# A change to a kernel

A Trainium2 kernel in raw Bass. Each change is traced through the code before it is run; then its result is given, and at the end why.

## The inputs

From the reference program:

~~~python
D_MODEL = 1024
BATCH = 1
SEQ = 256
DEPTH = 2
N_MIXERS = 2
N_A = (DEPTH + 1) // N_MIXERS
N_B = DEPTH // N_MIXERS
S5_WIDTH = D_MODEL
S5_GROUP = 16
S5_GROUPS = S5_WIDTH // S5_GROUP
S5_STATE = 64
S5_CHUNK = 128
S5_DT_MIN = 1e-3
S5_DT_MAX = 1e-1
N_HEADS = 8
HEAD_DIM = D_MODEL // N_HEADS
ATTN_WIDTH = N_HEADS * HEAD_DIM
MOBA_BLOCK = 256
MOBA_TOPK = 3
Q_BLOCK = 128
ROPE_THETA = 500000.0
ROT_DIM = HEAD_DIM // 4
D_FF = 2816
MACARON_WEIGHT = 0.5
EPS = 1e-6
GRID_W = 64
HEAD_DIM_2 = 64
ROPE_THETA_2 = 10000.0
NEG_INF = -1e30
A_HEADS = 8
A_KV_HEADS = 2
B_HEADS = 8
B_BRANCHES = ((128, 1), (512, 4), (2048, 16))
NUM_BUCKETS = 32
REL_MAX_DISTANCE = 1024
C_HEADS = 16
C_Q_RANK = 256
C_KV_RANK = 128
C_NOPE_DIM = 64
C_ROPE_DIM = 32
C_V_DIM = 64
D_FF_2 = 4 * D_MODEL
A_Q_W = A_HEADS * HEAD_DIM_2
A_KV_W = A_KV_HEADS * HEAD_DIM_2
B_W = B_HEADS * HEAD_DIM_2
AB_IN_W = A_Q_W + 2 * A_KV_W + 3 * B_W
AB_OUT_IN = A_Q_W + B_W
C_QK_DIM = C_NOPE_DIM + C_ROPE_DIM
def setup_inputs(seed=0):
    out = dict(first_inputs(seed))
    for name, value in second_inputs(seed + 1).items():
        if name != "x":
            out[name + "_2"] = value
    return out
def setup_inputs(seed=0):
    import zlib
    import numpy as np
    out = dict(_drawn_inputs(seed))
    spreads = {}
    factors = {'ffn_norm': 3.06,
     'mix_norm': 4.856,
     's5_a_re': 8.0,
     'moba_q_norm': 8.0,
     'moba_k_norm': 8.0,
     'norm_mix_g_2': 7.587,
     'norm_mlp_g_2': 2.716,
     'a_q_norm_g_2': 8.0,
     'a_k_norm_g_2': 8.0,
     'rel_bias_2': 3.854,
     'c_q_norm_g_2': 8.0,
     'c_kv_norm_g_2': 8.0,
     'final_norm_g_2': 2.713}
    for name, (base, spread) in spreads.items():
        noise = np.random.default_rng([zlib.crc32(name.encode()), seed]).standard_normal(out[name].shape)
        drawn = base * np.exp(spread * noise) if base else spread * noise
        out[name] = __import__('jax').numpy.asarray(drawn.astype(out[name].dtype))
    for name, factor in factors.items():
        out[name] = (out[name] * factor).astype(out[name].dtype)
    return out
~~~

## The kernel

This version passes the check below. Parts that the changes do not touch are left out, as marked.

~~~python
from contextlib import ExitStack
import numpy as np
import concourse.bass as bass
from concourse import mybir
ALU = mybir.AluOpType
ACT = mybir.ActivationFunctionType
AX = mybir.AxisListType
F32 = mybir.dt.float32
F32R = mybir.dt.float32r
BF16 = mybir.dt.bfloat16
P = 128
T = 256
# ... lines 13 to 30 left out
FIRST = {}
# ... lines 32 to 55 left out
def build(nc, wstream, xT, params, tgain, s5b, s5c, causal, onehot, logn, relb, out, scratch,
# ... lines 57 to 72 left out
    with ctx:
# ... lines 74 to 250 left out
        def evacuated(st, c):
            if c["v"]:
                return S(st + "_evac"), sum(x["v"] is not None for x in TOK[st][:c["q"] + 1])
            return S(st + "_tk"), 2 * c["n_dst"] + 2
        def normed_upto(st, c):
            return sum(TT * x["norm"][0] for x in TOK[st][:c["q"] + 1] if x["norm"])
        def token_major(k):
            return k < len(STAGES) and STAGES[k][0] in TOK
        def roots_upto(k):
            return sum(not token_major(n) for n in range(k + 1))
        @block.sync
        def _(sp):
            def load(n, i, slot):
                if i is not None or n >= NSLOT:
                    sp.wait_ge(S("wlo_ready"), at_iter(n - NSLOT + 1, NSLOT, i))
                src = wstream[n] if i is None else wstream[bass.ds(i * NSLOT + n, 1)].rearrange("o p c -> (o p) c")
                sp.dma_start(raw[:, slot, :], src).then_inc(S(f"raw_landed{slot}"), 16)
            def load_half(n, half):
                c = slice(half * CH // 2, (half + 1) * CH // 2)
                sp.dma_start(raw[:, n, c], wstream[n][:, c])\
                    .then_inc(S(f"half_landed{n}" if half == 0 else f"raw_landed{n}"), 16)
            def load_x(b):
                t = slice(2 * b, 2 * b + 2)
                sp.dma_start(h[:, t, :], xT.rearrange("(k p) t -> p k t", p=P)[:, t, :]).then_inc(S(f"x_loaded{b}"), 16)
            load_half(0, 0)
            sp.dma_start(par[:, 0:C_SD], params[:, 0:C_SD]).then_inc(S("gains_loaded"), 16)
            load_x(0)
            load_x(1)
            load_half(0, 1)
            load_x(2)
            load_x(3)
            load_half(1, 0)
            load_half(1, 1)
            sp.dma_start(par[:, C_SD:C_END], params[:, C_SD:C_END]).then_inc(S("par_loaded"), 16)
            load(2, None, 2)
            F5 = FIRST["s5"]
            with sp.Fori(0, F5 // NSLOT) as i:
                for n in range(NSLOT):
                    load(NSLOT + n, i, n)
            def one(n):
                load(n, None, n % NSLOT)
            def store_u(q):
                sp.wait_ge(S("s5_u"), q + 1)
                for x in range(2):
                    sp.dma_start(turned_u[x, 2 * q:2 * q + 2].rearrange("j i c e t -> (c e) (j i) t"),
                                 sq[64 * x:64 * x + 64, 2 * q:2 * q + 2, :].rearrange("p j (i t) -> p (j i) t", i=NPH))\
                        .then_inc(S("s5_ustored"), 16)
            def load_u(q):
                sp.wait_ge(S("s5_ustored"), 32 * (q + 1))
                for x in range(2):
                    sp.dma_start(uP[64 * x:64 * x + 64, 2 * q:2 * q + 2, :, :].rearrange("p j e t -> p j (e t)"),
                                 turned_u[x, 2 * q:2 * q + 2].rearrange("j i c e t -> (i c) j (e t)"))\
                        .then_inc(S("s5_uturned"), 16)
            def store_k():
                sp.wait_ge(S("s5_kc"), 2)
                for r in range(4):
                    sp.dma_start(turned_k[:, :, :, r, :].rearrange("g c j n -> (g c) j n"),
                                 us[32 * r:32 * r + 32, :, :].rearrange("p m (j n) -> p (m j) n", n=64))\
                        .then_inc(S("s5_kstored"), 16)
            def load_k():
                sp.wait_ge(S("s5_kstored"), 64)
                sp.wait_ge(S("s5_kcleared"), 1)
                for g in range(2):
                    for l in range(NPH):
                        row = 64 * g + 16 * l
                        sp.dma_start(Kp[row:row + 16, :, 16 * l:64],
                                     turned_k[g].rearrange("c j r n -> c (j r) n")[:, :, 0:64 - 16 * l])\
                            .then_inc(S("s5_kturned"), 16)
            def turn_y(j):
                sp.wait_ge(S("s5_g"), j + 1)
                sp.dma_start(turned_y[j].rearrange("x m c e t -> (x m c) (e t)"), gs[:, j % 2, :])\
                    .then_inc(S("s5_ystored"), 16)
                sp.wait_ge(S("s5_ystored"), 16 * (j + 1))
                for x in range(2):
                    sp.dma_start(sq[64 * x:64 * x + 64, j, :].rearrange("p (m t) -> p m t", m=NPH),
                                 turned_y[j, x].rearrange("m c e t -> (c e) m t")).then_inc(S("s5_yturned"), 16)
            one(F5 + 3)
            one(F5 + 4)
            sp.wait_ge(S("hidden_lo_ready"), FFN_IT)
            sp.dma_start(gs[:, 0, 0:KT * 16], params[:, C_DD:C_ALL]).then_inc(S("dd_loaded"), 16)
# ... lines 331 to 339 stand in the diff
            store_u(2)
            load_u(2)
# ... lines 342 to 350 stand in the diff
                for n in range(NSLOT):
                    load(NSLOT + n, i, n)
            sp.wait_ge(S("wlo_ready"), N_CHUNKS - NSLOT + 1)
            sp.dma_start(raw[:, N_CHUNKS % NSLOT, :], wstream[0]).then_inc(S(f"raw_landed{N_CHUNKS % NSLOT}"), 16)
            for pairs in ((0, 2), (2, 3), (3, 4)):
                t = slice(2 * pairs[0], 2 * pairs[1])
                sp.wait_ge(S("out_ready"), pairs[1])
                sp.dma_start(out.rearrange("(k p) t -> p k t", p=P)[:, t, :], h[:, t, :]).then_inc(S("out_stored"), 16)
            sp.wait_ge(S("out_stored"), 48)
        @block.gpsimd
        def _(pool):
            n_chain = [0]
            def chain(ins):
                n_chain[0] += 1
                ins.then_inc(S("pool_chain"), 1)
                pool.wait_ge(S("pool_chain"), n_chain[0])
            def norm_scale(k):
                for b in range(4):
                    pool.wait_ge(S("squared"), 4 * k + b + 1)
                    if b:
                        chain(pool.tensor_tensor(sq[:, 0:2, :], sq[:, 0:2, :], sq[:, 2 * b:2 * b + 2, :], ALU.add))
                    else:
                        chain(pool.tensor_tensor(sq[:, 0, :], sq[:, 0, :], power[:, 2:3].to_broadcast([P, T]), ALU.add))
                pool.tensor_tensor(sq[:, 0, :], sq[:, 0, :], sq[:, 1, :], ALU.add).then_inc(S("ss_summed"), 1)
                if token_major(k):
                    pool.wait_ge(S("ms_copied"), [n for n in range(k + 1) if token_major(n)].index(k) + 1)
                    pool.tensor_tensor(rtok[:, :], rtok[:, :], power[:, 0:1].to_broadcast([P, TT]), ALU.pow)\
                        .then_inc(S("rtok_ready"), 1)
            def token_rows(st):
                rows = [c for c in TOK[st] if c["dst"]]
                def roots(c):
                    b = c["n_dst"] % NROW
                    hn, w, _g = c["norm"]
                    pool.wait_ge(S(st + "_sq"), c["n_norm"] + 1)
                    ms = tred[b][:, :, 0:hn]
                    chain(pool.tensor_scalar(ms, ms, 1.0 / w, EPS, ALU.mult, ALU.add))
                    pool.tensor_tensor(trr[b][:, :, 0:hn], ms,
                                       power[:, 0:1].unsqueeze(2).to_broadcast([P, TT, hn]), ALU.pow)\
                        .then_inc(S(st + "_root"), 1)
                def turn_pairs(c):
                    b = c["n_dst"] % NROW
                    c0, hn, w, table, half = c["rope"]
                    pool.wait_ge(S(st + "_normed"), normed_upto(st, c))
                    cos, sin = rope(table, half)
                    x = tk[b][:, :, c0:c0 + hn * w].rearrange("p t (h d) -> p t h d", h=hn)
                    rope_steps(pool, chain, x, tsq[b][:, :, :].rearrange("p t c -> p (t c)"), cos, sin, half)
                    if c["dup"]:
                        for t in range(TT):
                            chain(pool.tensor_copy(
                                tsq[b][:, t, :].rearrange("p (v e d) -> p v e d", v=2, e=2),
                                tk[b][:, t, 0:128].rearrange("p (v d) -> p v d", v=2).unsqueeze(2)
                                .to_broadcast([P, 2, 2, 64])))
                    if c["dst"][0] == "ckv":
                        chain(pool.memset(krp[:, :, 0:64], 0.0))
                        chain(pool.tensor_copy(krp[:, :, 64:96], tk[b][:, :, 128:160]))
                    pool.nop().then_inc(S(st + "_roped"), 1)
                for n, c in enumerate(rows):
                    follows_norm = n > 0 and rows[n - 1]["norm"]
                    if c["norm"] and not follows_norm:
                        roots(c)
                    if n + 1 < len(rows) and c["norm"] and rows[n + 1]["norm"]:
                        roots(rows[n + 1])
                    if c["rope"]:
                        turn_pairs(c)
            def normalise(st):
                for s in range(len(HEADS[st])):
                    b = s % 2
                    pool.wait_ge(S(st + "_exp"), 2 * s + 2)
                    chain(pool.tensor_tensor(rinv[b][:, :], rs[b][:, :], power[:, 1:2].to_broadcast([P, TT]), ALU.pow))
                    pool.tensor_tensor(pm[b][:, :, :], pm[b][:, :, :],
                                       rinv[b][:, :].unsqueeze(2).to_broadcast([P, TT, T]), ALU.mult)\
                        .then_inc(S(st + "_pn"), 1)
            pool.memset(ones[:, :], 1.0 / D).then_inc(S("ones_set"), 1)
            pool.memset(zrow[:, :], 0.0).then_inc(S("ones_set"), 1)
            pool.memset(power[:, 2:3], EPS * D / P)
            pool.memset(power[:, 1:2], -1.0)
            chain(pool.memset(power[:, 0:1], -0.5))
            chain(pool.memset(LBp[:, :, :, :], 0.0))
            chain(pool.memset(m4[:, :, 0:1], 0.0))
            norm_scale(0)
# ... lines 431 to 941 left out
        def _(act):
            def split_hi(n, i=None):
                slot = n % NSLOT
                act.wait_ge(S(f"raw_landed{slot}"), at_iter(16 * (n // NSLOT + 1), 16 * BODY // NSLOT, i))
                if i is not None or n >= NSLOT:
                    act.wait_ge(S("w_used"), at_iter(n - NSLOT + 1, BODY, i))
                act.copy(whi[:, slot, :], raw[:, slot, :]).then_inc(S("whi_ready"), 1)
# ... lines 949 to 964 left out
            def out_projection(st, F):
                for q in range(3):
                    split_hi(F + q + 2)
                x_high(NORM_OF[st] + 1, before_last=lambda: split_hi(F + 5))
# ... lines 969 to 988 left out
                act.copy(m4[:, :, 1:NC], Q["mag2"].unsqueeze(2).to_broadcast([P, NP_S5, NC - 1])).then_inc(S("s5_m4"), 1)
                act.wait_ge(S("s5_bbar"), 1)
                for r in range(2):
                    for g in range(2):
                        rows = slice(64 * g, 64 * g + 64)
                        act.copy(LBp[rows, r, :, 16 * g:16 * g + 16], LB[rows, r, :, 3, :]).then_inc(S("s5_spread"), 1)
            def ffn(st):
                F = FIRST[st]
                if F:
                    split_hi(F + 2)
                    root(NORM_OF[st])
                    split_hi(F + 3)
                else:
                    root(0)
                silu(st, 0, None)
                split_hi(F + 4)
                hidden(st, 0, None, 0, 2, None)
                if F == 0:
                    first_c()
                def body(i, after=None):
                    for u in range(2):
                        c = F + 2 + 3 * u
                        if u or i is not None:
                            split_hi(c + 2, i)
                        split_hi(c + 3, i)
                        silu(st, 1 + u, i)
                        hidden(st, 1 + u, i, (1 + u) % 2, 2, F + 3 * (1 + u) - 2)
                        split_hi(c + 4, i)
                        if after and u == 0:
                            after()
                body(None)
                last = (FFN_IT - 1) // 2 - 1
                with act.Fori(1, last + (1 if F else 0)) as i:
                    body(i)
                if F == 0:
                    body(last, after=spread)
                split_hi(F + 3 * FFN_IT + 1)
                x_high(NORM_OF[st] + 1, squares_after="all" if st == "ffn1" else "before")
            def mlp(st):
                F = FIRST[st]
                split_hi(F + 2)
                root(NORM_OF[st])
                hidden(st, 0, None, 0, 3, None)
                with act.Fori(0, (MLP_IT - 1) // 3) as i:
                    for u in range(3):
                        c = F + 1 + 2 * u
                        split_hi(c + 2, i)
                        hidden(st, 1 + u, i, (1 + u) % 3, 3, F + 2 * (1 + u) - 4)
                        split_hi(c + 3, i)
                if st != "mlp1":
                    split_hi(F + 2 * MLP_IT + 1)
                    x_high(NORM_OF[st] + 1)
            def s5():
                F, k = FIRST["s5"], NORM_OF["s5"]
                def copy_B(f):
                    act.wait_ge(S("s5_bT"), f + 1)
                    act.copy(BT[:, f // 4, 8 * (f % 4):8 * (f % 4) + 8, :], ps[:, f % 4, :].rearrange("p (a b) -> p a b", a=8))\
                        .then_inc(S("s5_bt"), 1)
                def gelu(j):
                    act.wait_ge(S("s5_y"), j + 1)
                    if j >= 2:
                        act.wait_ge(S("s5_ystored"), 16 * (j - 1))
                    act.activation(gs[:, j % 2, :], ps[:, 4 + j % 2, 0:T], ACT.Gelu_apprx_tanh).then_inc(S("s5_g"), 1)
                def gelu_high(j):
                    act.wait_ge(S("s5_yturned"), 32 * (j + 1))
                    act.copy(xhi[:, j, :], sq[:, j, :]).then_inc(S("s5_ghi"), 1)
                split_hi(F + 2)
                for f in range(4):
                    copy_B(f)
                root(k)
                split_hi(F + 3)
                for f in range(4, 8):
                    copy_B(f)
                split_hi(F + 4)
                split_hi(F + 5)
                split_hi(F + 6)
                for j in range(KT):
                    gelu(j)
                    if j >= 2:
                        gelu_high(j - 2)
# ... lines 1069 to 1080 stand in the diff
            def project_rows(st):
                F, k = FIRST[st], NORM_OF[st]
                waiting = []
                def evacuate(c):
                    q, bank = c["q"], 4 + c["q"] % 3
                    act.wait_ge(S("w_used"), F + q + 1)
                    if q == 0:
                        act.wait_ge(S("rtok_ready"), ("moba", "ab", "mla").index(st) + 1)
                    if c["dst"]:
                        n = c["n_dst"]
                        if n >= NROW:
                            act.wait_ge(S(st + "_rowt"), n - NROW + 1)
                        if c["norm"]:
                            hn, w, _g = c["norm"]
                            for t in range(TT):
                                for hd in range(hn):
                                    last = act.activation(
                                        tsq[n % NROW][:, t, hd * w:(hd + 1) * w],
                                        ps[:, bank, t * 256 + hd * w:t * 256 + (hd + 1) * w], ACT.Square,
                                        scale=rtok[:, t:t + 1], accum_out=tred[n % NROW][:, t, hd:hd + 1])
                            last.then_inc(S(st + "_sq"), 1)
                        for t in range(TT):
                            act.activation(tk[n % NROW][:, t, 0:c["W"]], ps[:, bank, t * 256:t * 256 + c["W"]], ACT.Copy,
                                           scale=rtok[:, t:t + 1]).then_inc(S(st + "_tk"), 1)
                    if c["v"]:
                        c0, w, v0 = c["v"]
                        for t in range(TT):
                            last = act.activation(vtok[:, t, v0:v0 + w], ps[:, bank, t * 256 + c0:t * 256 + c0 + w],
                                                  ACT.Copy, scale=rtok[:, t:t + 1])
                        last.then_inc(S(st + "_evac"), 1)
                def turned(c):
                    n = c["n_dst"]
                    bank = 2 + n % 2
                    kind, i0 = c["dst"]
                    act.wait_ge(S(st + "_rowt"), n + 1)
                    if kind in "qk":
                        dst = (qT if kind == "q" else kT)[:, i0:i0 + 2, :]
                        if c["rev"]:
                            act.copy(dst.rearrange("p m (t c) -> p (m t) c", t=TT), reversed_tiles(bank2(bank)))\
                                .then_inc(S(st + "_rowT"), 1)
                        else:
                            act.copy(dst, bank2(bank)).then_inc(S(st + "_rowT"), 1)
                    elif kind == "cq":
                        act.copy(cqhi[:, :, :], bank2(bank)).then_inc(S("mla_cqhi"), 1)
                    else:
                        act.copy(ckhi[:, :], half_bank(bank, 0)).then_inc(S("mla_ckhi"), 1)
                        act.copy(kT[64:96, 0, :], half_bank(bank, 1)[64:96]).then_inc(S("mla_kr"), 1)
                for q, c in enumerate(TOK[st]):
                    split_hi(F + q + 2)
                    if q == 0:
                        root(k)
                    if st == "mla" and q == 1:
                        turned(waiting.pop(0))
                    evacuate(c)
                    if len(waiting) == NROW or (waiting and not c["dst"]):
                        turned(waiting.pop(0))
                    if c["dst"]:
                        waiting.append(c)
                if st == "mla":
                    split_hi(F + 4)
                for c in waiting:
                    turned(c)
            def attention(st):
                F, hs = FIRST[st], HEADS[st]
                n = len(hs)
                for s in range(n + 3):
                    if 0 <= s - 2 < n:
                        m = s - 2
                        act.wait_ge(S(st + "_pt"), m + 1)
                        if m >= 2:
                            act.wait_ge(S(st + "_pv"), m - 1)
                        if isinstance(hs[m]["bias"], int):
                            act.copy(pT[m % 2][:, :, :].rearrange("p m (t c) -> p (m t) c", t=TT),
                                     reversed_tiles(bank2(2 + m % 2))).then_inc(S(st + "_ptc"), 1)
                        elif hs[m]["bias"] == "mask":
                            act.copy(pT[m % 2][:, 0, :], half_bank(2 + m % 2, 0))
                            act.copy(pT[m % 2][:, 1, P:T], half_bank(2 + m % 2, 1)[:, P:T]).then_inc(S(st + "_ptc"), 1)
                        else:
                            act.copy(pT[m % 2][:, :, :], bank2(2 + m % 2)).then_inc(S(st + "_ptc"), 1)
                    if 0 <= s - 3 < n:
# ... lines 1161 to 1165 left out
                    if st == "mla" and s == n - 1:
                        split_hi(F + len(TOK[st]) + 4)
# ... lines 1168 to 1181 left out
            def mla_up():
# ... lines 1183 to 1208 left out
                split_hi(F + 3)
# ... lines 1210 to 1238 left out
            split_hi(2)
# ... lines 1240 to 1244 left out
            split_hi(3)
# ... lines 1246 to 1275 left out
        def _(dve):
# ... lines 1277 to 1281 left out
            def split_lo(n, i=None):
                slot = n % NSLOT
                dve.wait_ge(S("whi_ready"), at_iter(n + 1, BODY, i))
                dve.tensor_tensor(wlo[:, slot, :], raw[:, slot, :], whi[:, slot, :], ALU.subtract)\
                    .then_inc(S("wlo_ready"), 1)
# ... lines 1287 to 1334 left out
            def hidden(st, i0, i, b, per, n_up, ahead_of_low=None):
# ... lines 1336 to 1348 left out
                if ahead_of_low is not None:
                    split_lo(ahead_of_low)
# ... lines 1351 to 1354 left out
            def ffn(st):
                F, k = FIRST[st], NORM_OF[st]
                if F:
                    split_lo(F + 2)
                    inverse_root(k)
                    gate(st, 0, None, 0, F)
                    split_lo(F + 3)
# ... lines 1362 to 1367 left out
                def body(i):
                    for u in range(2):
                        c = F + 2 + 3 * u
                        if u or i is not None:
                            split_lo(c + 2, i)
                        gate(st, 1 + u, i, (1 + u) % 2, c)
                        split_lo(c + 3, i)
                        hidden(st, 1 + u, i, (1 + u) % 2, 2, c + 1)
                        split_lo(c + 4, i)
# ... lines 1377 to 1380 left out
                if st == "ffn1":
                    advance(k + 1, 0.5, range(4), acc_landed(st, n))
                    split_lo(n + 1)
                else:
                    advance(k + 1, 0.5, range(4), acc_landed(st, n), lambda b: split_lo(n + 1) if b == 1 else None)
            def mlp(st):
                F, k = FIRST[st], NORM_OF[st]
                split_lo(F + 2)
                inverse_root(k)
                hidden(st, 0, None, 0, 3, F)
                with dve.Fori(0, (MLP_IT - 1) // 3) as i:
                    for u in range(3):
                        c = F + 1 + 2 * u
                        split_lo(c + 2, i)
                        hidden(st, 1 + u, i, (1 + u) % 3, 3, c)
                        split_lo(c + 3, i)
                n = F + 2 * MLP_IT
                if k + 1 < N_NORMS - 1:
                    advance(k + 1, 1.0, range(4), acc_landed(st, n), lambda b: split_lo(n + 1) if b == 1 else None)
                else:
                    advance_last(k + 1, acc_landed(st, n))
            def out_projection(st, F, banks, phased=False):
                advance(NORM_OF[st] + 1, 1.0, banks, lambda b: (S("w_used"), F + b + 1),
                        before=lambda b: split_lo(F + b + 2), phased=phased)
# ... lines 1405 to 1418 left out
                                               op1=ALU.add))
                TS(Q["r"], Q["r"], PI, -PI, ALU.min, ALU.max).then_inc(S("s5_red"), 1)
                chain(TT_(Q["tA"], a_re, a_re, ALU.mult))
                chain(TT_(Q["tB"], a_im, a_im, ALU.mult))
                chain(TT_(Q["den"], Q["tA"], Q["tB"], ALU.add))
                chain(dve.reciprocal(Q["den"], Q["den"]))
            def s5_coefficients():
                dve.wait_ge(S("s5_sin"), 2)
                chain(TT_(Q["c"], Q["sh"], Q["sh"], ALU.mult))
                chain(TS(Q["c"], Q["c"], -2.0, 1.0, ALU.mult, ALU.add))
                chain(TT_(Q["lr"], Q["mag"], Q["c"], ALU.mult))
                chain(TT_(Q["li"], Q["mag"], Q["s"], ALU.mult))
                chain(TS(Q["nr"], Q["lr"], 1.0, None, ALU.subtract))
                for o, p, q, op in (("cr", Q["nr"], Q["li"], ALU.add), ("ci", Q["li"], Q["nr"], ALU.subtract)):
                    chain(TT_(Q["tA"], p, a_re, ALU.mult))
                    chain(TT_(Q["tB"], q, a_im, ALU.mult))
                    chain(TT_(Q["tA"], Q["tA"], Q["tB"], op))
                    chain(TT_(Q[o], Q["tA"], Q["den"], ALU.mult))
                chain(TT_(Q["mag2"], Q["mag"], Q["mag"], ALU.mult))
                chain(TT_(Q["tA"], Q["s"], Q["s"], ALU.mult))
                chain(TS(Q["e2c"], Q["tA"], -2.0, 1.0, ALU.mult, ALU.add))
                chain(TT_(Q["tB"], Q["s"], Q["c"], ALU.mult))
                chain(TS(Q["e2s"], Q["tB"], 2.0, None, ALU.mult))
                chain(TT_(Q["mag2"], Q["mag2"], Q["mag2"], ALU.mult))
                chain(TT_(Q["tA"], Q["e2s"], Q["e2s"], ALU.mult))
                chain(TT_(Q["tB"], Q["e2s"], Q["e2c"], ALU.mult))
                chain(TS(Q["e2c"], Q["tA"], -2.0, 1.0, ALU.mult, ALU.add))
                TS(Q["e2s"], Q["tB"], 2.0, None, ALU.mult).then_inc(S("s5_coefs"), 1)
            def s5():
                F, k = FIRST["s5"], NORM_OF["s5"]
                rstd_p = rstd[:, :].rearrange("p (t i) -> p i t", i=NPH).unsqueeze(1).to_broadcast([P, 2, NPH, NC])
                def scaled(q):
                    dve.wait_ge(S("w_used"), F + q + 1)
                    for m in range(2):
                        dve.tensor_tensor(sq[:, 2 * q + m, :].rearrange("p (i t) -> p i t", i=NPH),
                                          half_bank(4 + q, m).rearrange("p (t i) -> p i t", i=NPH),
                                          rstd_p[:, m], ALU.mult).then_inc(S("s5_u" if m else "s5_u0"), 1)
                def turn_back(j):
                    b = j % 2
                    dve.wait_ge(S("s5_v"), j + 1)
                    if j >= 2:
                        dve.wait_ge(S("s5_scan"), 2 * (j - 1))
                        dve.wait_ge(S("s5_a"), 2 * (j - 1))
                    dve.tensor_tensor(t1[b][:, :, :, :], four(b), turn(Ec, j), ALU.mult)
                    dve.tensor_tensor(t2[b][:, :, :, :], four(b), turn(Es, j), ALU.mult).then_inc(S("s5_t"), 1)
                def scan(j):
                    dve.wait_ge(S("s5_a"), 2 * j + 2)
                    if j == 0:
                        dve.wait_ge(S("s5_m4"), 1)
                    if j >= 2:
                        dve.wait_ge(S("s5_p"), j - 1)
                    m = m4[:, 4 * j:4 * j + 4, :].rearrange("p r c -> p (r c)")
                    for ri in range(2):
                        dve.tensor_tensor_scan(ps[:, 2 + j % 2, ri * T:(ri + 1) * T], m,
                                               t1[j % 2][:, ri, :, :].rearrange("p r c -> p (r c)"), 0.0,
                                               ALU.mult, ALU.add).then_inc(S("s5_scan"), 1)
                def turn_on(j):
                    dve.wait_ge(S("s5_scan"), 2 * j + 2)
                    if j >= 2:
                        dve.wait_ge(S("s5_y"), j - 1)
                        dve.wait_ge(S("s5_h"), 2 * (j - 1))
                    dve.tensor_tensor(p1[j % 2][:, :, :, :], four(2 + j % 2), turn(Ec, j), ALU.mult)
                    dve.tensor_tensor(p2[j % 2][:, :, :, :], four(2 + j % 2), turn(Es, j), ALU.mult).then_inc(S("s5_p"), 1)
                def gelu_low(j):
                    dve.wait_ge(S("s5_ghi"), j + 1)
                    dve.tensor_tensor(xlo[:, j, :], sq[:, j, :], xhi[:, j, :], ALU.subtract).then_inc(S("s5_glo"), 1)
                split_lo(F + 2)
                dve.wait_ge(S("s5_kmm"), 1)
                dve.wait_ge(S("dd_loaded"), 16)
                kc = us[:, :, :].rearrange("p m (j n) -> p (m j) n", n=64)
                kps = ps[:, 6, :].rearrange("p (j n) -> p j n", n=64)
                dd = gs[:, 0, 0:KT * 16].rearrange("p (j n) -> p j n", n=16)
                dve.tensor_tensor(kc[:, :, 0:16], kps[:, :, 0:16], dd, ALU.add).then_inc(S("s5_kc"), 1)
                dve.tensor_copy(kc[:, :, 16:64], kps[:, :, 16:64]).then_inc(S("s5_kc"), 1)
                inverse_root(k)
                scaled(0)
                split_lo(F + 3)
                scaled(1)
                split_lo(F + 4)
                scaled(2)
# ... lines 1499 to 1508 stand in the diff
                    scan(j)
# ... lines 1510 to 1520 stand in the diff
                        dve.wait_ge(S("s5_ylo"), q)
# ... lines 1522 to 1527 stand in the diff
                for q, c in enumerate(TOK[st]):
                    split_lo(F + q + 2)
                    if st == "ab" and q == 0:
                        dve.wait_ge(S("bvec_sum"), 1)
                        dve.wait_ge(S("rb_loaded"), 48)
                        dve.tensor_tensor(bvec[:, :], ps[0:8, 1, :], lgn[:, :], ALU.add).then_inc(S("bvec_ready"), 1)
                    if not c["norm"]:
                        continue
                    if st == "mla" and q == 1:
                        dve.wait_ge(S("mla_cqhi"), 1)
                        dve.tensor_tensor(cqlo[:, :, :], bank2(2), cqhi[:, :, :], ALU.subtract)\
                            .then_inc(S("mla_cqlo"), 1)
                    hn, w, g = c["norm"]
                    b = c["n_dst"] % NROW
                    if c["n_norm"] == 0 and st == "moba":
                        dve.wait_ge(S("tg_loaded"), 16)
                    dve.wait_ge(S(st + "_root"), c["n_norm"] + 1)
                    dve.wait_ge(S(st + "_tk"), 2 * c["n_dst"] + 2)
                    for t in range(TT):
                        for hd in range(hn):
                            x = tk[b][:, t, hd * w:(hd + 1) * w]
                            dve.scalar_tensor_tensor(out=x, in0=x, scalar=trr[b][:, t, hd:hd + 1], in1=tg[:, g:g + w],
                                                     op0=ALU.mult, op1=ALU.mult).then_inc(S(st + "_normed"), 1)
            def attention(st, o_banks):
                F, hs = FIRST[st], HEADS[st]
                n = len(hs)
                for s in range(n + 3):
                    if s < n:
                        b, hd = s % 2, hs[s]
                        dve.wait_ge(S(st + "_sc"), s + 1)
                        if s >= 2:
                            dve.wait_ge(S(st + "_exp"), 2 * (s - 1))
                        src = bank2(b)
                        if hd["bias"] is not None:
                            if hd["n_bias"] == 0:
                                dve.wait_ge(S("mask_loaded" if st == "moba" else "bias_loaded"),
                                            16 if st == "moba" else 128)
                            for t in range(TT):
                                i = hd["bias"]
                                w = n_keys(hd, t)
                                if i == "mask":
                                    add = mask[:, t, 0:w]
                                else:
                                    row_ = biasA[:, i, :] if i < 5 else biasB[:, i - 5, :]
                                    add = row_[:, P - P * t:P - P * t + T]
                                dve.scalar_tensor_tensor(out=lg[b][:, t, 0:w], in0=ps[:, b, t * T:t * T + w],
                                                         scalar=hd["scale"], in1=add, op0=ALU.mult, op1=ALU.add)\
                                    .then_inc(S(st + "_lg"), 1)
                            dve.wait_ge(S(st + "_lg"), 2 * hd["n_bias"] + 2)
                            src = lg[b][:, :, :]
                        if hd["bias"] == "mask":
                            for t in range(TT):
                                chain(dve.reduce_max(mx[b][:, t:t + 1], lg[b][:, t, 0:n_keys(hd, t)], AX.X))
                        else:
                            chain(dve.reduce_max(mx[b][:, :], src, AX.X))
                        dve.tensor_scalar(nmx[b][:, :], mx[b][:, :], -hd["scale"] if hd["bias"] is None else -1.0,
                                          None, ALU.mult).then_inc(S(st + "_nmx"), 1)
                    if st == "mla" and s == n:
                        split_lo(F + len(TOK[st]) + 4)
                    if 0 <= s - 3 < n and hs[s - 3]["row"] + hs[s - 3]["dv"] == P:
                        tile = hs[s - 3]["tile"]
                        dve.wait_ge(S(st + "_ohi"), tile + 1)
                        dve.tensor_tensor(ylo[:, tile, :], ps[:, 4 + tile % 2, 0:T], yhi[:, tile, :], ALU.subtract)\
                            .then_inc(S(st + "_olo"), 1)
                out_projection(st, F + len(TOK[st]) + (3 if st == "mla" else 0), o_banks)
            def mla_up():
                F = FIRST["mla"] + 2
                split_lo(F + 2)
                dve.wait_ge(S("mla_ckhi"), 1)
                dve.wait_ge(S("mla_kr"), 1)
                dve.tensor_tensor(cklo[:, :], half_bank(3, 0), ckhi[:, :], ALU.subtract).then_inc(S("mla_cklo"), 1)
                cos, sin = rope(C_RC, 16)
                for u in range(4):
                    dve.wait_ge(S("mla_qtok"), 2 * u + 2)
                    rope_steps(dve, chain, qtok[:, :, 4 * (u % 2):4 * (u % 2) + 4, 64:96],
                               tsq[0][:, :, :].rearrange("p t c -> p (t c)"), cos, sin, 16)
                    dve.nop().then_inc(S("mla_qroped"), 1)
                    if u == 2:
                        split_lo(F + 3)
                for m in range(4):
# ... lines 1608 to 1629 left out
            split_lo(2)
            s5_angles()
            split_lo(3)
# ... lines 1633 to 1749 left out
~~~

## The check

Each version is built for the chip and then run in the instruction-level simulator with its race detector on. The run must end, and the outputs must be finite and agree with the reference within bounds. A version can fail by a data race, a semaphore race, a deadlock, NaN or inf, wrong values, a read of memory that it has not written, or a refusal by the build. The simulator fills memory that was never written with NaN and refuses most reads of bytes that still belong to an earlier tile. The race detector takes semaphore waits and drains, with what follows from them, as order. Queue order serves between TensorE's matmuls and transposes, except in the row-tile case below; on another engine it does not order a compute instruction's write after an earlier compute instruction's read, whatever the distance. It also counts as data races, when nothing orders them, two engines on one PSUM bank and 32-partition quadrant, reads included; two matmuls from different row tiles of one tiling mode into one bank and quadrant; and two Pool instructions in which different Q7 cores both read or both write the same 16 partitions, the cores being counted from each operand's start partition. A wait on an engine's compute instruction covers its earlier compute instructions. Most reads of SBUF or PSUM bytes last written under another tensor's name are refused, padding included.

## Change 1, to the kernel above

~~~diff
--- before.py
+++ after.py
@@ -331,9 +331,9 @@
             one(F5 + 5)
             store_k()
             store_u(0)
-            load_k()
             load_u(0)
             store_u(1)
+            load_k()
             one(F5 + 6)
             load_u(1)
             one(F5 + 7)
@@ -342,9 +342,9 @@
             one(F5 + 8)
             store_u(3)
             load_u(3)
-            one(F5 + 9)
             for j in range(KT):
                 turn_y(j)
+            one(F5 + 9)
             one(F5 + 10)
             one(F5 + 11)
             with sp.Fori(F5 // NSLOT + 3, N_CHUNKS // NSLOT - 1) as i:
@@ -1069,12 +1069,14 @@
                 gelu_high(KT - 2)
                 gelu_high(KT - 1)
                 for q in range(4):
-                    if q:
+                    if q in (1, 2):
                         split_hi(F + 4 + q + 2)
                     act.wait_ge(S("w_used"), F + 4 + q + 1)
                     if q:
                         act.wait_ge(S("s5_us"), q)
                     act.activation(gs[:, :, :], bank2(GLU_BANKS[q]), ACT.Sigmoid).then_inc(S("s5_sig"), 1)
+                    if q == 2:
+                        split_hi(F + 9)
                     act.wait_ge(S("s5_us"), q + 1)
                     act.copy(yhi[:, 2 * q:2 * q + 2, :], us[:, :, :]).then_inc(S("s5_yhi"), 1)
                 out_projection("s5", F + 8)
@@ -1499,10 +1501,9 @@
                 split_lo(F + 5)
                 turn_back(0)
                 turn_back(1)
-                scaled(3)
                 scan(0)
                 turn_on(0)
-                split_lo(F + 6)
+                scaled(3)
                 for j in range(1, KT):
                     if j + 1 < KT:
                         turn_back(j + 1)
@@ -1510,11 +1511,12 @@
                     turn_on(j)
                     if j >= 5:
                         gelu_low(j - 5)
+                split_lo(F + 6)
                 for j in range(KT - 5, KT):
                     gelu_low(j)
                 for q in range(4):
                     t = slice(2 * q, 2 * q + 2)
-                    if q:
+                    if q in (1, 2):
                         split_lo(F + 4 + q + 2)
                     dve.wait_ge(S("s5_sig"), q + 1)
                     if q:
@@ -1522,6 +1524,7 @@
                     dve.tensor_tensor(us[:, :, :], sq[:, t, :], gs[:, :, :], ALU.mult).then_inc(S("s5_us"), 1)
                     dve.wait_ge(S("s5_yhi"), q + 1)
                     dve.tensor_tensor(ylo[:, t, :], us[:, :, :], yhi[:, t, :], ALU.subtract).then_inc(S("s5_ylo"), 1)
+                split_lo(F + 9)
                 out_projection("s5", F + 8, OUT_BANKS, phased=True)
             def project_rows(st):
                 F, k = FIRST[st], NORM_OF[st]
~~~

### Trace

1. The diff, hunk by hunk.
   - SP hunk 1: `load_k()` moves behind `load_u(0)` and `store_u(1)`. It touches `Kp`, `uP`, `turned_k`, `s5_kstored`, `s5_kcleared`, `s5_uturned`.
   - SP hunk 2: `one(F5 + 9)` moves behind all eight `turn_y(j)`. It touches `raw` and `wlo_ready`.
   - ACT hunk: `split_hi(F + 9)` moves from before the q=3 wait to after the q=2 Sigmoid.
   - DVE hunk 1: `scaled(3)` moves behind `turn_on(0)`. It touches bank 7, `sq[:, 6:8]`, `s5_u`.
   - DVE hunks 1 and 2: `split_lo(F + 6)` moves behind the j loop.
   - DVE hunks 2 and 3: `split_lo(F + 9)` moves behind the q loop.

2. Slot count. The prologue loads chunks 0, 1 and `load(2, None, 2)`; the loop then loads `NSLOT + n` up to F5+2 and `one(F5 + 3)` follows. So NSLOT is 3: `one(n)` waits `wlo_ready >= n-2`, and `split_hi(n)` waits `w_used >= n-2`.

3. Does moving `load_k` close a cycle? `store_u(1)` waits `s5_u >= 2`, hence `scaled(1)`, which needs `w_used >= F+2` and DVE's `split_lo(F + 3)`. That needs ACT's `split_hi(F + 3)`, behind `copy_B` and `root(k)`. None of these printed lines waits on `s5_kturned`. The PE's use of `Kp` is left out; printed, the kernel product itself comes before `s5_kc`.

4. Does `load_u(0)` lose an order it had from `load_k`'s two waits? It reads `turned_u` after `s5_ustored >= 32`, with only `store_u(0)`'s two DMAs issued, so that count is complete. Its destination is `uP`, whose allocation is left out. `store_u(0)` follows `s5_u >= 1`, which on DVE follows `s5_kmm` and `s5_kc`. No printed line shows `uP` sharing bytes with `Kp` or `us`. `load_k` keeps both waits. `load_u(1)` still needs 64, the full count of both stores. The Trainium skill's DMA page warns about shared counts, and here no increment is added ahead of a wait.

5. `scaled(3)` later: can `scan(0)` or `turn_on(0)` need it? `scan(0)` waits `s5_a >= 2` and `s5_m4 >= 1`; `turn_on(0)` waits `s5_scan >= 2`. Tiles 0 and 1 come from `load_u(0)`, and both `turn_back` calls already stood before `scaled(3)`. SP reaches `store_u(3)` after `one(F5 + 8)`, which needs `wlo_ready >= F+6`; `split_lo(F + 5)` is earlier on DVE. At j=1, `turn_back(2)` follows `scaled(3)`. Tiles 6 and 7 then get `load_u(3)`. No cycle shows.

6. Can bank 7 be overwritten before the late read, since `s5_p >= 1` no longer covers it? Tile work uses banks 0/1, 2/3 and 4/5. A GLU matmul needs `xhi`, hence `s5_yturned`, hence `turn_y(0)`, which SP issues after `store_u(3)` passed `s5_u >= 4`. That wait closes the bank question for matmuls that consume gelu output. For `sq[:, 6:8]`, `load_u(3)` waits `s5_ustored >= 128` before any `turn_y`, so both stores have read it.

7. `split_lo(F + 6)` behind the loop. In the loop, j=5 calls `gelu_low(0)`, which needs `s5_ghi`, then `s5_yturned`, then `turn_y(0)`. With `one(F5 + 9)` in its old place SP would wait `wlo_ready >= F+7` ahead of `turn_y(0)`, a cycle. The diff moves that load too, so SP goes from `load_u(3)` into `turn_y(0)`. At j=7, `gelu_low(2)` is met likewise. Then `split_lo(F + 6)` needs `whi_ready >= F+7`; ACT does `split_hi(F + 6)` before `gelu(0)`, from the early `one(F5 + 6)`. The cycle is avoided.

8. GLU loop.
   - q=1: ACT `split_hi(F + 7)` needs `w_used >= F+5`; DVE `split_lo(F + 7)` follows.
   - q=2: `split_hi(F + 8)` needs `w_used >= F+6` and an early raw load. After Sigmoid 2, `split_hi(F + 9)` needs `w_used >= F+7`, already waited by that Sigmoid, and the raw load behind `turn_y(7)` and `wlo_ready >= F+7`. DVE gave that in step 7, and every `gelu_high` had already needed the turns.
   - q=3: `w_used >= F+8` needs `wlo` of F+7, given at q=1. DVE then gets sig 4 and yhi 4 and runs `split_lo(F + 9)`.

9. Are the shared counters in order? Both splits run F+6, F+7, F+8, F+9, and `out_projection("s5", F + 8)` begins at F+10. `one(F5 + 10)` needs F+8 and `one(F5 + 11)` needs F+9, both given. The next loop's first load, F+12, needs F+10, given by the moved `split_lo(F + 9)`. The raw slot of F+9 is overwritten only after `split_lo(F + 6)` read it.

10. Could the phased PE output projection need `wlo` of F+9 before finishing GLU chunk F+7? The PE lines are left out; `w_used` counts F+7 ahead of F+8 and F+9, so the printed lines give no such cycle.

11. Forecast: a pass. The riskiest new order is the late `scaled(3)` read of bank 7, closed by `sp.wait_ge(S("s5_u"), q + 1)` in `store_u(3)` before `turn_y(0)`. The moved `split_lo(F + 6)` is matched by the moved load. What remains is unseen: PE order and any bytes `uP` shares.

Verdict before the run: it passes the check (chance of passing: 82 in 100).

### Result

The version passed the check. It also gave the right result on a Trainium2 chip.

## Why change 1 passed

A near version deadlocked:

~~~text
DeadlockException: Deadlock detected!
simulate(): machine quiescent with 8 timeline(s) still parked — deadlock:
  Core 0: ACT waits for SP, SP waits for DVE, DVE waits for ACT.
  The program has branches, so an instruction said to be still to come may never run.
  Core 0: ACT is stuck at I-9688 (Activation, kernel.py:1051): s5_ystored (Sem122) is 0 and must be >= 16. SP I-242 (DMACopy, kernel.py:321) would add 16, but comes 1 instruction after I-240, where SP is stuck; 7 more instructions would add to it.
[cut]
~~~

From that version to this one:

~~~diff
--- before.py
+++ after.py
@@ -343,7 +343,7 @@
             store_u(3)
             load_u(3)
-            one(F5 + 9)
             for j in range(KT):
                 turn_y(j)
+            one(F5 + 9)
             one(F5 + 10)
             one(F5 + 11)
~~~

The riskiest edit moves `split_lo(F + 6)` behind the DVE loop `for j in range(1, KT)`. That loop calls `gelu_low(0)` at j = 5. It waits `s5_ghi` >= 1, which comes from `gelu_high(0)` on ACT, after `gelu(2)`. `gelu(2)` waits `s5_ystored` >= 16, the increment of the store in `turn_y(0)` on SP.

What keeps this open is `one(F5 + 9)` standing behind the `turn_y(j)` loop. `one(F5 + 9)` waits `wlo_ready` >= F+7, and only `split_lo(F + 6)` brings that count. In the passing order SP goes from `load_u(3)` to `turn_y(0)` without needing it.

The near version differs only in the place of that load. Its message shows ACT parked with `s5_ystored` at 0, needing 16. SP's I-242 would add it but stands behind I-240, where SP is stuck. I-240 is likely the wait of `one(F5 + 9)`. DVE waits for ACT, likely at `s5_ghi` in `gelu_low(0)`; the cut message does not print that wait. One more plus seven further increments match the eight `turn_y` stores.

The deciding rule comes from the code, and the message confirms it: an in-order SP queue must not wait for a split that its own later DMAs enable. The passing version was also right on the chip.

The trace in hindsight. Step 7 decided it: it found the cycle that the near version ran into and closed it with the moved load. Its path goes through `s5_yturned`. The message shows ACT stopping earlier, at the `s5_ystored` wait of `gelu(2)`, on the same `turn_y(0)`.

Step 11 ranks the late bank 7 read as riskiest, though the load order is what the near run shows breaking.

Steps 3, 4 and 10 rested on left-out lines: the PE's use of `Kp`, the allocation of `uP`, and the PE order. The pass leaves none of these as a failure in the simulator, and the chip result was right too.

To carry over. When a split that frees a ring slot is moved behind a loop, check that the load waiting on it is not queued ahead of DMAs which that loop itself needs, following the waits through every engine.
